# Rebased starting counts of six hand-written semaphores in the attention and RG-LRU phases, with their waits

A Trainium2 kernel in raw Bass, reviewed for correctness before it was run.

## The reference

~~~python
import math
import jax, jax.numpy as jnp
from jax import lax
import numpy as np
D_MODEL = 1024
BATCH = 1
SEQ = 1024
DEPTH = 2
A_HEADS = 8
A_HEAD_DIM = 64
A_WIDTH = A_HEADS * A_HEAD_DIM
IDX_HEADS = 8
IDX_DIM = 64
TOPK_MAX = 256
Q_BLOCK = 128
REL_BUCKETS = 32
REL_MAX_DIST = 128
B_HEADS = 4
B_KEY_DIM = 64
B_VAL_DIM = 128
B_KEY_WIDTH = B_HEADS * B_KEY_DIM
B_VAL_WIDTH = B_HEADS * B_VAL_DIM
GATE_RANK = 16
GATE_NORMALIZER = 16.0
GLA_CHUNK = 64
LRU_WIDTH = D_MODEL
LRU_BLOCKS = 4
LRU_BLOCK_DIM = LRU_WIDTH // LRU_BLOCKS
CONV_WIDTH = 4
LRU_C = 8.0
EPS = 1e-6
N_EVEN = (DEPTH + 1) // 2
N_ODD = DEPTH // 2
EVEN_SPLIT_SIZES = (
    A_WIDTH, A_WIDTH, A_WIDTH, A_WIDTH,
    IDX_HEADS * IDX_DIM, IDX_DIM, IDX_HEADS,
    B_KEY_WIDTH, B_KEY_WIDTH, B_VAL_WIDTH,
    B_VAL_WIDTH, GATE_RANK,
)
EVEN_IN = sum(EVEN_SPLIT_SIZES)
MIX_WIDTH_EVEN = A_WIDTH + B_VAL_WIDTH
kernel_name = "hybrid_dsa_gla_rglru_sandwich"
def split_points(sizes):
    pts, acc = [], 0
    for sz in sizes[:-1]:
        acc += sz
        pts.append(acc)
    return pts
def rmsnorm(x, w):
    xf = x.astype(jnp.float32)
    y = xf * lax.rsqrt(jnp.mean(xf * xf, axis=-1, keepdims=True) + EPS)
    return (y * w.astype(jnp.float32)).astype(x.dtype)
def t5_bucket(rel):
    n = jnp.maximum(rel, 0)
    max_exact = REL_BUCKETS // 2
    nf = jnp.maximum(n, 1).astype(jnp.float32)
    large = max_exact + (jnp.log(nf / max_exact) / math.log(REL_MAX_DIST / max_exact)
                         * (REL_BUCKETS - max_exact)).astype(jnp.int32)
    large = jnp.minimum(large, REL_BUCKETS - 1)
    return jnp.where(n < max_exact, n, large)
def dsa_attention(q, k, v, q_idx, k_idx, w_idx, rel_table):
    b, s, h, dh = q.shape
    topk = min(TOPK_MAX, s // 4)
    nblk = s // Q_BLOCK
    key_pos = jnp.arange(s)
    def to_blocks(t):
        return jnp.moveaxis(t.reshape(b, nblk, Q_BLOCK, *t.shape[2:]), 1, 0)
    def block_fn(args):
        qb, qib, wb, blk = args
        q_pos = blk * Q_BLOCK + jnp.arange(Q_BLOCK)
        causal = key_pos[None, :] <= q_pos[:, None]
        il = jnp.einsum('bthd,bsd->bths', qib, k_idx).astype(jnp.float32) * IDX_DIM ** -0.5
        score = jnp.einsum('bth,bths->bts', wb.astype(jnp.float32), jax.nn.relu(il))
        score = jnp.where(causal[None], score, -jnp.inf)
        _, idx = lax.top_k(score, topk)
        valid = idx <= q_pos[None, :, None]
        k_sel = jax.vmap(lambda kk, ii: kk[ii])(k, idx)
        v_sel = jax.vmap(lambda vv, ii: vv[ii])(v, idx)
        bias = rel_table[t5_bucket(q_pos[None, :, None] - idx)].astype(jnp.float32)
        logits = jnp.einsum('bthd,btkhd->bthk', qb, k_sel).astype(jnp.float32) * dh ** -0.5
        logits = logits + jnp.moveaxis(bias, -1, -2)
        logits = jnp.where(valid[:, :, None, :], logits, -jnp.inf)
        p = jax.nn.softmax(logits, axis=-1).astype(v.dtype)
        return jnp.einsum('bthk,btkhd->bthd', p, v_sel)
    outs = lax.map(block_fn, (to_blocks(q), to_blocks(q_idx), to_blocks(w_idx),
                              jnp.arange(nblk)))
    return jnp.moveaxis(outs, 0, 1).reshape(b, s, h, dh)
def gla_chunked(q, k, v, log_a):
    b, s, h, dk = q.shape
    dv = v.shape[-1]
    c = GLA_CHUNK
    n = s // c
    f32 = jnp.float32
    def chunk(t):
        return t.astype(f32).reshape(b, n, c, h, t.shape[-1])
    qc = chunk(q) * dk ** -0.5
    kc, vc, gc = chunk(k), chunk(v), chunk(log_a)
    G = jnp.cumsum(gc, axis=2)
    G_last = G[:, :, -1:]
    q_dec = qc * jnp.exp(G)
    k_dec = kc * jnp.exp(-G)
    k_tail = kc * jnp.exp(G_last - G)
    A = jnp.einsum('bnihd,bnjhd->bnhij', q_dec, k_dec)
    mask = jnp.tril(jnp.ones((c, c), dtype=bool))
    A = jnp.where(mask, A, 0.0)
    o_intra = jnp.einsum('bnhij,bnjhv->bnihv', A, vc)
    chunk_state = jnp.einsum('bnjhd,bnjhv->bnhdv', k_tail, vc)
    decay = jnp.exp(G_last[:, :, 0])
    def step(S, inp):
        d, u = inp
        return d[..., None] * S + u, S
    S0 = jnp.zeros((b, h, dk, dv), f32)
    _, S_prev = lax.scan(step, S0, (jnp.moveaxis(decay, 1, 0), jnp.moveaxis(chunk_state, 1, 0)))
    S_prev = jnp.moveaxis(S_prev, 0, 1)
    o_inter = jnp.einsum('bnihd,bnhdv->bnihv', q_dec, S_prev)
    return (o_intra + o_inter).reshape(b, s, h, dv)
def head_rmsnorm(o):
    of = o.astype(jnp.float32)
    return of * lax.rsqrt(jnp.mean(of * of, axis=-1, keepdims=True) + EPS)
def causal_dwconv(x, w, bias):
    s = x.shape[1]
    xp = jnp.pad(x, ((0, 0), (CONV_WIDTH - 1, 0), (0, 0)))
    y = xp[:, 0:s] * w[0]
    for j in range(1, CONV_WIDTH):
        y = y + xp[:, j:j + s] * w[j]
    return y + bias
def rglru(x, w_a, b_a, w_x, b_x, lam):
    b, s, w = x.shape
    xb = x.reshape(b, s, LRU_BLOCKS, LRU_BLOCK_DIM)
    r = jax.nn.sigmoid((jnp.einsum('bsnd,nde->bsne', xb, w_a).reshape(b, s, w) + b_a).astype(jnp.float32))
    i = jax.nn.sigmoid((jnp.einsum('bsnd,nde->bsne', xb, w_x).reshape(b, s, w) + b_x).astype(jnp.float32))
    log_a = -LRU_C * r * jax.nn.softplus(-lam.astype(jnp.float32))
    a = jnp.exp(log_a)
    mult = jnp.sqrt(-jnp.expm1(2.0 * log_a))
    u = mult * (i * x.astype(jnp.float32))
    def combine(e1, e2):
        a1, b1 = e1
        a2, b2 = e2
        return a1 * a2, a2 * b1 + b2
    _, hs = lax.associative_scan(combine, (a, u), axis=1)
    return hs.astype(x.dtype)
def setup_inputs(seed: int = 0) -> dict:
    key = jax.random.key(seed)
    ks = jax.random.split(key, 20)
    f32 = jnp.float32
    def nrm(k, shape, scale):
        return jax.random.normal(k, shape, f32) * scale
    u = jax.random.uniform(ks[16], (N_ODD, LRU_WIDTH), f32, 0.9, 0.999)
    a0 = u ** (1.0 / LRU_C)
    return {
        'x': nrm(ks[0], (BATCH, SEQ, D_MODEL), 1.0),
        'rel_bias': nrm(ks[1], (REL_BUCKETS, A_HEADS), 0.2),
        'pre_norm': 1.0 + nrm(ks[2], (DEPTH, D_MODEL), 0.05),
        'post_norm': 1.0 + nrm(ks[3], (DEPTH, D_MODEL), 0.05),
        'even_w_in': nrm(ks[4], (N_EVEN, D_MODEL, EVEN_IN), D_MODEL ** -0.5),
        'even_gate_w2': nrm(ks[5], (N_EVEN, GATE_RANK, B_KEY_WIDTH), GATE_RANK ** -0.5),
        'even_gate_b2': nrm(ks[6], (N_EVEN, B_KEY_WIDTH), 0.1),
        'even_w_out': nrm(ks[7], (N_EVEN, MIX_WIDTH_EVEN, D_MODEL), MIX_WIDTH_EVEN ** -0.5),
        'odd_w_in': nrm(ks[8], (N_ODD, D_MODEL, 2 * LRU_WIDTH), D_MODEL ** -0.5),
        'odd_conv_w': nrm(ks[9], (N_ODD, CONV_WIDTH, LRU_WIDTH), CONV_WIDTH ** -0.5),
        'odd_conv_b': nrm(ks[10], (N_ODD, LRU_WIDTH), 0.02),
        'odd_w_a': nrm(ks[11], (N_ODD, LRU_BLOCKS, LRU_BLOCK_DIM, LRU_BLOCK_DIM), LRU_BLOCK_DIM ** -0.5),
        'odd_b_a': nrm(ks[12], (N_ODD, LRU_WIDTH), 0.02),
        'odd_w_x': nrm(ks[13], (N_ODD, LRU_BLOCKS, LRU_BLOCK_DIM, LRU_BLOCK_DIM), LRU_BLOCK_DIM ** -0.5),
        'odd_b_x': nrm(ks[14], (N_ODD, LRU_WIDTH), 0.02),
        'odd_lambda': jnp.log(a0) - jnp.log1p(-a0),
        'odd_w_out': nrm(ks[15], (N_ODD, LRU_WIDTH, D_MODEL), LRU_WIDTH ** -0.5),
    }
def reference(x, rel_bias, pre_norm, post_norm, even_w_in, even_gate_w2, even_gate_b2,
              even_w_out, odd_w_in, odd_conv_w, odd_conv_b, odd_w_a, odd_b_a, odd_w_x,
              odd_b_x, odd_lambda, odd_w_out):
    b, s, _ = x.shape
    even_pts = split_points(EVEN_SPLIT_SIZES)
    for layer in range(DEPTH):
        h = rmsnorm(x, pre_norm[layer])
        if layer % 2 == 0:
            e = layer // 2
            proj = h @ even_w_in[e]
            (aq, ak, av, ag, iq, ik, iw, bq, bk, bv, bg, blr) = jnp.split(proj, even_pts, axis=-1)
            a_out = dsa_attention(
                aq.reshape(b, s, A_HEADS, A_HEAD_DIM),
                ak.reshape(b, s, A_HEADS, A_HEAD_DIM),
                av.reshape(b, s, A_HEADS, A_HEAD_DIM),
                iq.reshape(b, s, IDX_HEADS, IDX_DIM), ik,
                iw * IDX_HEADS ** -0.5, rel_bias)
            a_out = a_out.reshape(b, s, A_WIDTH) * jax.nn.silu(ag)
            gate_logit = (blr @ even_gate_w2[e] + even_gate_b2[e]).astype(jnp.float32)
            log_a = jax.nn.log_sigmoid(gate_logit) / GATE_NORMALIZER
            g_out = gla_chunked(
                bq.reshape(b, s, B_HEADS, B_KEY_DIM),
                bk.reshape(b, s, B_HEADS, B_KEY_DIM),
                bv.reshape(b, s, B_HEADS, B_VAL_DIM),
                log_a.reshape(b, s, B_HEADS, B_KEY_DIM))
            g_out = head_rmsnorm(g_out).reshape(b, s, B_VAL_WIDTH).astype(x.dtype) * jax.nn.silu(bg)
            mix = jnp.concatenate([a_out, g_out], axis=-1) @ even_w_out[e]
        else:
            o = layer // 2
            proj = h @ odd_w_in[o]
            xr, g = jnp.split(proj, [LRU_WIDTH], axis=-1)
            xr = causal_dwconv(xr, odd_conv_w[o], odd_conv_b[o])
            hr = rglru(xr, odd_w_a[o], odd_b_a[o], odd_w_x[o], odd_b_x[o], odd_lambda[o])
            mix = (hr * jax.nn.silu(g)) @ odd_w_out[o]
        x = x + rmsnorm(mix, post_norm[layer])
    return x
_drawn_inputs = setup_inputs
def setup_inputs(seed=0):
    import zlib
    import numpy as np
    out = dict(_drawn_inputs(seed))
    spreads = {}
    factors = {'rel_bias': 3.087, 'odd_b_a': 22.387, 'odd_b_x': 8.0}
    for name, (base, spread) in spreads.items():
        noise = np.random.default_rng([zlib.crc32(name.encode()), seed]).standard_normal(out[name].shape)
        drawn = base * np.exp(spread * noise) if base else spread * noise
        out[name] = __import__('jax').numpy.asarray(drawn.astype(out[name].dtype))
    for name, factor in factors.items():
        out[name] = (out[name] * factor).astype(out[name].dtype)
    return out
~~~

## The kernel before

This version passed the check below.

Parts that the change does not touch are left out, as marked.

~~~python
from contextlib import ExitStack, contextmanager
import numpy as np
import concourse.bass as bass
from concourse import mybir
F32 = mybir.dt.float32
F32R = mybir.dt.float32r
BF16 = mybir.dt.bfloat16
I32 = mybir.dt.int32
ALU = mybir.AluOpType
ACT = mybir.ActivationFunctionType
P = 128
T = 1024
D = 1024
NT = T // P
KD = D // P
HALF = 512
A_HEADS, A_DIM = 8, 64
PAIRS = A_HEADS // 2
TOPK = 256
B_HEADS, B_KEY, B_VAL = 4, 64, 128
CHUNK = 64
NCH = T // CHUNK
RANK = 16
BUCKETS, MAX_DIST = 32, 128
NEAR = 2 * P
LRU_BLOCKS = 4
EPS = 1e-6
LRU_C = 8.0
NEG = -3.0e38
AQ, AK, AV, AG = 0, 512, 1024, 1536
IQ, IK, BQ, BV, BG, BLR = 2048, 2560, 2632, 3144, 3656, 4168
IW_BLR_AT = 96
QBS = list(range(TOPK // P, NT))
GROUPS = ([2, 5, 7], [3, 4, 6])
COL = {qb: n for n, qb in enumerate(GROUPS[0] + GROUPS[1])}
BITS = 31
LOGIT_SCALE = (A_DIM ** -0.5, 1.0)
# ... lines 38 to 55 left out
def build(nc, x, rel_bias, pre_norm, post_norm, even_w_in, even_gate_w2, gate_b2, even_w_out,
          odd_w_in, odd_channels, odd_w_a, odd_w_x, odd_w_out, near_buckets, out):
    ctx = ExitStack()
    KB = 1024
    BASE = 16512
# ... lines 61 to 64 left out
    def dram(name, shape):
        return nc.dram_tensor(name, shape, F32).ap()
    def sem(name):
        return ctx.enter_context(nc.semaphore(name))
# ... lines 69 to 117 left out
    SM = R1 + 40 * KB + 256
# ... lines 119 to 193 left out
    ps = ctx.enter_context(nc.psum_tensor("ps", [P, 8, HALF], F32))
# ... lines 195 to 202 left out
    C_BQK, C_BV, C_AG, C_BG, C_AV, C_PAIR, C_WOE, C_ODD, C_WOO = 4, 8, 12, 16, 20, 24, 32, 40, 56
    def dst_slot(c):
        return c % 2 if C_PAIR <= c < C_WOE else c % 4
    Q_IQ, Q_MIX, Q_IW, Q_BQK, Q_BV, Q_AG, Q_BG, Q_GATE, Q_AV, Q_PAIR = 0, 8, 10, 11, 19, 35, 43, 51, 55, 71
# ... lines 207 to 236 left out
    near_ready, s_full, s_masked, max_ready, exp_done = (sem(n) for n in ("near_ready", "s_full", "s_masked", "max_ready", "exp_done"))
    turn_full, turn_out, pv_done, out_done = sem("turn_full"), sem("turn_out"), sem("pv_done"), sem("out_done")
    gt_in = [sem("gt_in0"), sem("gt_in1")]
    g_back_in, sig_done, silu_done, mixT_full, mix_done = (sem(n) for n in ("g_back_in", "sig_done", "silu_done", "mixT_full", "mix_done"))
    row_in, units_begun = sem("row_in"), sem("units_begun")
    ms_hi, ms_lo, mix_full, post_rms, post_done, x1_ready = (sem(n) for n in ("ms_hi", "ms_lo", "mix_full", "post_rms", "post_done", "x1_ready"))
    x1_in, x1_out = [sem("x1_in0"), sem("x1_in1")], [sem("x1_out0"), sem("x1_out1")]
    rms1_ready, h1_ready, h1_turned, h1h_done, h1l_done = (sem(n) for n in ("rms1_ready", "h1_ready", "h1_turned", "h1h_done", "h1l_done"))
    par_in, lam_1, lam_3 = sem("par_in"), sem("lam_1"), sem("lam_3")
    gw_in, gw_hi, gw_lo, gw_used = sem("gw_in"), sem("gw_hi"), sem("gw_lo"), sem("gw_used")
    xr_ready, conv_done, xch_done, xcl_done = sem("xr_ready"), sem("conv_done"), sem("xch_done"), sem("xcl_done")
    odd_full, xr_pad, sgg_done, silu_g_done = sem("odd_full"), sem("xr_pad"), sem("sgg_done"), sem("silu_g_done")
    gate_full, gate_sig, decay_done, tanh_done, ratio_done, mult_done, y_done = (
        sem(n) for n in ("gate_full", "gate_sig", "decay_done", "tanh_done", "ratio_done", "mult_done", "y_done"))
    x2_in, o2_out = [sem("x2_in0"), sem("x2_in1")], [sem("o2_out0"), sem("o2_out1")]
    ys_hi, ys_lo, mix2_full, post2_rms, post2_done, x2_ready = (sem(n) for n in ("ys_hi", "ys_lo", "mix2_full", "post2_rms", "post2_done", "x2_ready"))
    dve_step, act_step, pool_step, pe_step = sem("dve_step"), sem("act_step"), sem("pool_step"), sem("pe_step")
    S_BANK = [2, 4]
    def keys(qb):
        return max(NEAR, (qb + 1) * P)
    UNITS = [(e, qb) for e in range(2) for qb in range(NT)]
# ... lines 258 to 263 left out
    NU, NG = len(UNITS), len(TURNS)
    block = ctx.enter_context(nc.Block())
    @block.sync
    def _(sp):
# ... lines 268 to 330 left out
        load_raw(C_PAIR + 1)
        for p in range(PAIRS):
            load_raw(C_PAIR + 2 * p + 2)
            load_raw(C_PAIR + 2 * p + 3)
# ... lines 335 to 337 left out
                for hf in range(2):
                    sp.wait_ge(gate_out[hf], 16 * KD)
            sp.wait_ge(proj_free, Q_PAIR + 4 * p + 4)
            for e in range(2):
                if p:
                    sp.wait_ge(s_full, NU * (p - 1) + NT * (e + 1))
                src = slice(64 * e, 64 * e + 64)
                for dst, half in ((qS[0:64, e, :], stH[src, 0, :]), (qS[64:P, e, :], stL[src, 0, :]),
                                  (kSH[0:64, e, :], stH[src, 1, :]), (kSH[64:P, e, :], stH[src, 1, :]),
                                  (kSL[0:64, e, :], stL[src, 1, :]), (kSL[64:P, e, :], stL[src, 1, :])):
                    sp.dma_start(dst.bitcast(F32), half.bitcast(F32)).then_inc(stacked[e], 16)
                if p:
                    sp.wait_ge(near_ready, NU * (p - 1) + NT * (e + 1))
                sp.dma_start(near[:, e, :], bass.AP(tensor=bias_d.tensor, offset=(2 * p + e) * P * 3 * P + P - 1,
                                                    ap=[[3 * P - 1, P], [1, NEAR]])).then_inc(near_in[e], 16)
        for k in range(2, KD):
            load_raw(C_WOE + k)
        load_raw(C_ODD)
        load_raw(C_ODD + 1)
        sp.wait_ge(out_done, PAIRS * NU)
        sp.dma_start(g_back[:, :, :], gla_d.rearrange("(t p) n -> p t n", p=P)).then_inc(g_back_in, 16)
        sp.dma_start(wpost[:, :], row(post_norm[0])).then_inc(row_in, 16)
        for e in range(2):
            sp.wait_ge(stacked[e], 96 * PAIRS)
        for k in range(KD):
            if k >= 2:
                sp.wait_ge(silu_done, k - 1)
            sp.dma_start(gt[:, k % 2, :], gate_d[k]).then_inc(gt_in[k % 2], 16)
        sp.wait_ge(mix_done, KD)
        sp.dma_start(wpre1[:, :], row(pre_norm[1])).then_inc(row_in, 16)
        for t in range(NT + 2):
            if t < NT:
                if t >= 2:
                    sp.wait_ge(x1_out[t % 2], 16 * (t // 2))
                    sp.wait_ge(h1_ready, t - 1)
                sp.dma_start(xt1[:, t % 2, :], x[0, t * P:(t + 1) * P, :]).then_inc(x1_in[t % 2], 16)
            if t >= 1 and t - 1 < NT:
                u = t - 1
                sp.wait_ge(x1_ready, u + 1)
# ... lines 377 to 383 left out
        load_gates(0)
        for n in range(LRU_BLOCKS):
            for j in range(4):
                c = C_ODD + 4 * n + j + 2
                load_raw(c)
            if n + 1 < LRU_BLOCKS:
                sp.wait_ge(gw_lo, n + 1)
                load_gates(n + 1)
# ... lines 392 to 405 left out
    def _(pool):
# ... lines 407 to 478 left out
        def near_bias(p, u):
            e, qb = UNITS[u]
            w = min(NEAR, (qb + 1) * P)
            if u % NT == 0:
                pool.wait_ge(near_in[e], 16 * p + 16)
            pool.wait_ge(s_masked, NU * p + u + 1)
            dst = mask_of(qb)[:, (qb + 1) * P - w:]
            pool.tensor_tensor(dst, nearm[:, qb, NEAR - w:NEAR], near[:, e, NEAR - w:NEAR], ALU.add).then_inc(near_ready, 1)
        with rounds(pool, PAIRS - 1) as p:
            for u in range(NU):
                near_bias(p, u)
                if u == 0:
                    low_pair(C_PAIR + 2 * p + 2, 0)
                if u == 4:
                    low_pair(C_PAIR + 2 * p + 3, 1)
        for u in range(NU):
            near_bias(PAIRS - 1, u)
            if u % 2:
                low(C_WOE + u // 2)
# ... lines 498 to 514 left out
        def odd_weights(n, last):
            low_odd(C_ODD + 4 * n + 2, 2)
            low_odd(C_ODD + 4 * n + 3, 3)
            low_gates(n)
            if not last:
                low_odd(C_ODD + 4 * n + 4, 0)
                low_odd(C_ODD + 4 * n + 5, 1)
        with rounds(pool, LRU_BLOCKS - 1) as n:
            odd_weights(n, False)
        odd_weights(LRU_BLOCKS - 1, True)
        for k in range(KD):
            low(C_WOO + k)
        for t in range(NT):
            pool.wait_ge(ys_hi, t + 1)
            if t >= 2:
                pool.wait_ge(mix2_full, t - 1)
            pool.tensor_tensor(ysL[:, t % 2, :, :], y[:, :, t * P:(t + 1) * P], ysH[:, t % 2, :, :].bitcast(F32),
                               ALU.subtract).then_inc(ys_lo, 1)
    @block.scalar
    def _(act):
        def high(c):
            act.wait_ge(raw_in[c % 2], 16 * (c // 2 + 1))
            if C_WOE <= c < C_ODD or c >= C_WOO:
                k = c - (C_WOE if c < C_ODD else C_WOO)
                if c < C_ODD:
                    act.wait_ge(proj_full, Q_PAIR + 4 * PAIRS)
                else:
                    act.wait_ge(odd_full, 2 + 8 * LRU_BLOCKS)
                act.activation((woH if c < C_ODD else w2oH)[:, k, :], raw_row[:, c % 2, :], ACT.Copy).then_inc(w_hi, 1)
                return
            if 4 <= c < C_PAIR + 2:
                act.wait_ge(proj_full, used_up(c - 4))
            act.activation(wH[:, dst_slot(c), :, :], raw[:, c % 2, :, :], ACT.Copy).then_inc(w_hi, 1)
        steps = Tally(act_step)
        def own(ins):
            steps(ins)
            act.wait_ge(act_step, steps.n)
        def square(t, tile, ss, junk):
            own(act.activation(junk[:, :], tile, ACT.Square, accum_out=ss[:, t:t + 1]))
        def root(t, ss, done):
            act.activation(rms[:, t:t + 1], ss[:, t:t + 1], ACT.Sqrt, bias=epst, scale=1.0 / D).then_inc(done, 1)
        act.dma_start(reltab[:, :], rel_bias[:, :]).then_inc(w2_in, 16)
        act.dma_start(nbt[:, :], near_buckets[:, :]).then_inc(w2_in, 16)
        act.dma_start(b2, gate_b2).then_inc(w2_in, 16)
        act.wait_ge(const_done, 3)
        def norm0(t):
            act.wait_ge(x_in[t % 2], 16 * (t // 2 + 1))
# ... lines 562 to 661 left out
                    act.wait_ge(o_out, u)
                act.activation(g_nat[:, u, :], ps[:, b, :], ACT.Copy)
                for h in range(B_HEADS):
                    ins = act.activation(gjunk[:, h, :], ps[:, b, h * B_VAL:(h + 1) * B_VAL], ACT.Square,
                                         accum_out=gssq[:, u * B_HEADS + h:u * B_HEADS + h + 1])
                ins.then_inc(o_out, 1)
        act.wait_ge(o_out, NT)
        act.activation(grms, gssq, ACT.Sqrt, bias=epst, scale=1.0 / B_VAL).then_inc(o_out, 1)
        for s in range(2):
            high(C_AV + 2 * s + 2)
            high(C_AV + 2 * s + 3)
            for t in range(NT):
                q = Q_AV + NT * s + t
                act.wait_ge(proj_full, q + 1)
                act.activation(v[:, t, s * NEAR:(s + 1) * NEAR], ps[:, q % 2, 0:NEAR], ACT.Copy).then_inc(proj_free, 1)
        act.wait_ge(par_in, 16)
        own(act.activation(lam_e, lam, ACT.Abs))
        act.activation(lam_e, lam_e, ACT.Exp, scale=-1.0).then_inc(lam_1, 1)
        act.sem_inc(turn_out, 2)
        def split_pair(f):
            j, hf = divmod(f, 2)
            act.activation(stH[:, j, hf * HALF:(hf + 1) * HALF], ps[:, 0, :], ACT.Copy, scale=LOGIT_SCALE[j]).then_inc(proj_high, 1)
        for f in range(4):
            act.wait_ge(proj_full, Q_PAIR + f + 1)
            split_pair(f)
        def high_pair(c, s, p):
            act.wait_ge(raw_in[s], 16 * (C_PAIR // 2 + p + 2))
            act.wait_ge(proj_full, Q_PAIR + 2 * (c - C_PAIR - 1))
            act.activation(wH[:, s, :, :], raw[:, s, :, :], ACT.Copy).then_inc(w_hi, 1)
        def attention(p, last):
            for u in range(NU + 1):
                if u < NU:
                    e, qb = UNITS[u]
                    w = (qb + 1) * P
                    act.wait_ge(max_ready, NU * p + u + 1)
                    act.activation(prob[:, u % 2, 0:w], prob[:, u % 2, 0:w], ACT.Exp, bias=nmx[:, u % 2:u % 2 + 1],
                                   accum_out=lsum[:, u % 4:u % 4 + 1]).then_inc(exp_done, 1)
                    if last and u % 2:
                        high(C_WOE + u // 2)
                    if not last and u == 0:
                        high_pair(C_PAIR + 2 * p + 2, 0, p)
                    if not last and u == 4:
                        high_pair(C_PAIR + 2 * p + 3, 1, p)
                if not last and u >= 4 and u % 4 == 0:
                    f = u // 4 - 1
                    if f == 0:
                        for e in range(2):
                            act.wait_ge(stacked[e], 96 * p + 96)
                    act.wait_ge(proj_full, Q_PAIR + 4 * p + 4 + f + 1)
                    split_pair(f)
                if u:
                    for g in per_unit[u - 1]:
                        first, m = TURNS[g]
                        act.wait_ge(turn_full, 2 + NG * p + g + 1)
                        act.wait_ge(pv_done, NG * p + g + 1)
                        act.activation(pT[:, g % 2, 0:m * P], ps[:, (1, 6)[g % 2], 0:m * P], ACT.Copy).then_inc(turn_out, 1)
        with rounds(act, PAIRS - 1) as p:
            attention(p, False)
        attention(PAIRS - 1, True)
        for k in range(KD):
            act.wait_ge(gt_in[k % 2], 16 * (k // 2 + 1))
            if k >= 2:
                act.wait_ge(mix_done, k - 1)
            act.activation(sg[:, k % 2, :], gt[:, k % 2, :], ACT.Sigmoid).then_inc(sig_done, 1)
        high(C_ODD)
        high(C_ODD + 1)
        act.wait_ge(mix_done, KD)
        def split_mix(t):
            if t >= 2:
                act.wait_ge(mix_full, t - 1)
            act.activation(msH[:, t % 2, :, :], mixT[:, :, t * P:(t + 1) * P], ACT.Copy).then_inc(ms_hi, 1)
        split_mix(0)
        split_mix(1)
        for t in range(NT + 1):
            if t < NT:
                b = S_BANK[t % 2]
                act.wait_ge(mix_full, t + 1)
                own(act.activation(junk2[:, :].rearrange("p (b w) -> p b w", b=2), ps[:, b:b + 2, :], ACT.Square, accum_out=ssq[:, t:t + 1]))
                root(t, ssq, post_rms)
                if t + 2 < NT:
                    split_mix(t + 2)
                act.wait_ge(x1_ready, t + 1)
                square(t, xt1[:, t % 2, :], ssq, junk2)
                root(t, ssq, rms1_ready)
            if t:
                u = t - 1
                act.wait_ge(h1_turned, u + 1)
                act.activation(h1H[:, :, u * P:(u + 1) * P], ps[:, 6:8, :].rearrange("p b (k n) -> p (b k) n", n=P),
                               ACT.Copy).then_inc(h1h_done, 1)
        act.wait_ge(xr_pad, 1)
        def high_odd(c, s, n):
            act.wait_ge(odd_full, 2 * (c - C_ODD - 2))
            act.activation(wH[:, s, :, :], raw[:, s % 2, :, :], ACT.Copy).then_inc(w_hi, 1)
        def odd_block(n, last):
            act.wait_ge(raw_in[0], 16 * (2 * n + C_ODD // 2 + 2))
            high_odd(C_ODD + 4 * n + 2, 2, n)
            act.wait_ge(raw_in[1], 16 * (2 * n + C_ODD // 2 + 2))
            high_odd(C_ODD + 4 * n + 3, 3, n)
            act.wait_ge(gw_in, 32 * n + 32)
            act.wait_ge(gate_full, 4 * n)
            act.activation(gwH[:, :, :, :], gw_raw[:, :, :, :], ACT.Copy).then_inc(gw_hi, 1)
            for j in range(2):
                for hf in range(2):
                    act.wait_ge(odd_full, 2 + 8 * n + 2 * j + hf + 1)
                    act.wait_ge(conv_done, 2 * n + j)
                    act.activation(xr[:, 3 + hf * HALF:3 + (hf + 1) * HALF], ps[:, hf, :], ACT.Copy).then_inc(xr_ready, 1)
                act.wait_ge(conv_done, 2 * n + j + 1)
                act.activation(xcH[:, j, :], xc[:, j, :], ACT.Copy).then_inc(xch_done, 1)
            if not last:
                act.wait_ge(raw_in[0], 16 * (2 * n + C_ODD // 2 + 3))
                high_odd(C_ODD + 4 * n + 4, 0, n)
            for j in range(2):
                act.wait_ge(y_done, 2 * n + j + 1)
                for hf in range(2):
                    act.wait_ge(odd_full, 2 + 8 * n + 4 + 2 * j + hf + 1)
                    act.activation(silu_g[:, j, hf * HALF:(hf + 1) * HALF], ps[:, hf, :], ACT.Sigmoid).then_inc(sgg_done, 1)
                if not last and j == 0:
                    act.wait_ge(raw_in[1], 16 * (2 * n + C_ODD // 2 + 3))
                    high_odd(C_ODD + 4 * n + 5, 1, n)
            for j in range(2):
                J = 2 * n + j
                act.wait_ge(y_done, J + 2)
                for g, dst, bias in ((0, t_r, bias_a), (1, t_i, bias_x)):
                    act.wait_ge(gate_full, 4 * n + 2 * j + g + 1)
                    b = S_BANK[g]
                    act.activation(dst[:, :].rearrange("p (b w) -> p b w", b=2), ps[:, b:b + 2, :], ACT.Sigmoid,
                                   bias=bias[:, bass.ds(J, 1)]).then_inc(gate_sig, 1)
                act.wait_ge(gate_sig, 4 * n + 2 * j + 1)
                act.activation(t_a[:, :], t_r[:, :], ACT.Exp, scale=lam_n[:, bass.ds(J, 1)]).then_inc(decay_done, 1)
                act.activation(t_t[:, :], t_r[:, :], ACT.Tanh, scale=lam_p[:, bass.ds(J, 1)]).then_inc(tanh_done, 1)
                act.wait_ge(ratio_done, J + 1)
                act.activation(t_r[:, :], t_t[:, :], ACT.Sqrt).then_inc(mult_done, 1)
        act.wait_ge(lam_3, 1)
        with rounds(act, LRU_BLOCKS - 1) as n:
            odd_block(n, False)
        odd_block(LRU_BLOCKS - 1, True)
        for k in range(KD):
            high(C_WOO + k)
        act.wait_ge(y_done, KD + 2)
        def split_y(t):
            if t >= 2:
                act.wait_ge(mix2_full, t - 1)
            act.activation(ysH[:, t % 2, :, :], y[:, :, t * P:(t + 1) * P], ACT.Copy).then_inc(ys_hi, 1)
        split_y(0)
        split_y(1)
        for t in range(NT):
            b = S_BANK[t % 2]
            act.wait_ge(mix2_full, t + 1)
            own(act.activation(junk3[:, :].rearrange("p (b w) -> p b w", b=2), ps[:, b:b + 2, :], ACT.Square, accum_out=ssq[:, t:t + 1]))
            root(t, ssq, post2_rms)
            if t + 2 < NT:
                split_y(t + 2)
    @block.vector
    def _(dve):
        steps = Tally(dve_step)
        def own(ins):
            steps(ins)
            dve.wait_ge(dve_step, steps.n)
        dve.sem_inc(s_masked, NT)
        dve.sem_inc(silu_g_done, 2)
        dve.sem_inc(y_done, 2)
        dve.wait_ge(small_in, 16)
        for t in range(NT + 1):
            if t < NT:
                dve.wait_ge(rms_ready, t + 1)
                own(dve.reciprocal(rstd[:, t:t + 1], rms[:, t:t + 1]))
                if t >= 2:
                    dve.wait_ge(h_turned, t - 1)
                dve.scalar_tensor_tensor(hn0[:, t % 2, :], xt0[:, t % 2, :], rstd[:, t:t + 1], wpre0[:, :],
                                         ALU.mult, ALU.mult).then_inc(h_ready, 1)
            if t:
                u = t - 1
                dve.wait_ge(hh_done, u + 1)
                b = S_BANK[u % 2]
                toks = slice(u * P, (u + 1) * P)
                dve.tensor_tensor(hL[:, :, toks], ps[:, b:b + 2, :].rearrange("p b (k n) -> p (b k) n", n=P),
                                  hH[:, :, toks].bitcast(F32), ALU.subtract).then_inc(hl_done, 1)
        for c in range(4):
            for hf in range(2):
# ... lines 841 to 969 left out
            j, hf = divmod(f, 2)
            cols = slice(hf * HALF, (hf + 1) * HALF)
            dve.scalar_tensor_tensor(stL[:, j, cols], ps[:, 0, :], LOGIT_SCALE[j], stH[:, j, cols].bitcast(F32),
                                     ALU.mult, ALU.subtract).then_inc(proj_free, 1)
        for f in range(4):
            dve.wait_ge(proj_high, Q_IW + f + 1)
            low_pair_result(f)
        dve.wait_ge(gla_out, 16 * NT)
        def attention(p, last):
            for u in range(NU + 2):
                s = u % 2
                if u < NU:
                    e, qb = UNITS[u]
                    w = (qb + 1) * P
                    banks, wb = pieces(w)
                    b = S_BANK[s]
                    dve.wait_ge(s_full, NU * p + u + 1)
                    dve.wait_ge(near_ready, NU * p + u + 1)
                    ends = per_unit[u - 2][-1] + 1 if u >= 2 else (per_unit[u - 2][-1] + 1 - NG)
                    dve.wait_ge(turn_full, 2 + NG * p + ends)
                    dve.sem_inc(units_begun, 1)
                    dve.tensor_tensor_reduce(out=prob[:, s, 0:w].rearrange("p (b w) -> p b w", b=banks),
                                             in0=ps[:, b:b + banks, 0:wb],
                                             in1=mask_of(qb).rearrange("p (b w) -> p b w", b=banks),
                                             scale=1.0, scalar=NEG, op0=ALU.add, op1=ALU.max,
                                             accum_out=mx[:, s:s + 1]).then_inc(s_masked, 1)
                    dve.wait_ge(s_masked, NT + NU * p + u + 1)
                    dve.tensor_scalar(nmx[:, s:s + 1], mx[:, s:s + 1], -1.0, None, ALU.mult).then_inc(max_ready, 1)
                if not last and u >= 5 and u % 4 == 1 and u // 4 - 1 < 4:
                    f = u // 4 - 1
                    dve.wait_ge(proj_high, Q_IW + 4 + 4 * p + f + 1)
                    low_pair_result(f)
                if 1 <= u <= NU:
                    dve.wait_ge(exp_done, NU * p + u)
                    r = (u - 1) % 4
                    own(dve.reciprocal(rl[:, r:r + 1], lsum[:, r:r + 1]))
                if u >= 2:
                    e, qb = UNITS[u - 2]
                    r = (u - 2) % 4
                    dve.wait_ge(pv_done, 2 + NG * p + per_unit[u - 2][-1] + 1)
                    cols = a_nat[:, qb, :].rearrange("p (a e n) -> p a e n", e=2, n=A_DIM)[:, bass.ds(p, 1), e, :]
                    dve.tensor_scalar(cols, ps[:, 7:8, e * A_DIM:(e + 1) * A_DIM], rl[:, r:r + 1], None, ALU.mult).then_inc(out_done, 1)
        with rounds(dve, PAIRS - 1, (steps, NU)) as p:
            attention(p, False)
        attention(PAIRS - 1, True)
        for k in range(KD):
            dve.wait_ge(mixT_full, k + 1)
# ... lines 1017 to 1021 left out
        def after(t, full_rms, xt, tmp, x_in_sems, posts, xs, wait_out=None):
            b = S_BANK[t % 2]
            dve.wait_ge(full_rms, t + 1)
            own(dve.reciprocal(rstd[:, t:t + 1], rms[:, t:t + 1]))
            if wait_out is not None:
                wait_out()
            dve.scalar_tensor_tensor(tmp[:, t % 2, :].rearrange("p (b w) -> p b w", b=2), ps[:, b:b + 2, :], rstd[:, t:t + 1],
# ... lines 1029 to 1033 left out
        for t in range(NT + 1):
# ... lines 1035 to 1042 left out
            if t:
                u = t - 1
                dve.wait_ge(h1h_done, u + 1)
                toks = slice(u * P, (u + 1) * P)
                dve.tensor_tensor(h1L[:, :, toks], ps[:, 6:8, :].rearrange("p b (k n) -> p (b k) n", n=P),
                                  h1H[:, :, toks].bitcast(F32), ALU.subtract).then_inc(h1l_done, 1)
        dve.memset(xr[:, 0:3], 0.0).then_inc(xr_pad, 1)
        dve.wait_ge(mix_full, NT)
        with rounds(dve, LRU_BLOCKS, (steps, 2 * 3 + 2 * 5)) as n:
            for j in range(2):
                J = bass.ds(2 * n + j, 1)
                dve.wait_ge(xr_ready, 4 * n + 2 * j + 2)
                own(dve.tensor_scalar(xc[:, j, :], xr[:, 0:T], conv_w[:, J, 0], conv_b[:, J], ALU.mult, ALU.add))
                for i in range(1, 4):
                    ins = dve.scalar_tensor_tensor(xc[:, j, :], xr[:, i:i + T], conv_w[:, J, i], xc[:, j, :], ALU.mult, ALU.add)
                    if i < 3:
                        own(ins)
                    else:
                        ins.then_inc(conv_done, 1)
            for j in range(2):
                dve.wait_ge(xch_done, 2 * n + j + 1)
                dve.wait_ge(gate_full, 4 * n)
                dve.tensor_tensor(xcL[:, j, :], xc[:, j, :], xcH[:, j, :].bitcast(F32), ALU.subtract).then_inc(xcl_done, 1)
            for j in range(2):
                for hf in range(2):
                    cols = slice(hf * HALF, (hf + 1) * HALF)
                    dve.wait_ge(sgg_done, 4 * n + 2 * j + hf + 1)
                    dve.tensor_tensor(silu_g[:, j, cols], ps[:, hf, :], silu_g[:, j, cols], ALU.mult).then_inc(silu_g_done, 1)
            for j in range(2):
                dve.wait_ge(tanh_done, 2 * n + j + 1)
                own(dve.tensor_scalar(t_r[:, :], t_t[:, :], 1.0, None, ALU.add))
                own(dve.reciprocal(t_r[:, :], t_r[:, :]))
                dve.scalar_tensor_tensor(t_t[:, :], t_t[:, :], 2.0, t_r[:, :], ALU.mult, ALU.mult).then_inc(ratio_done, 1)
                dve.wait_ge(gate_sig, 4 * n + 2 * j + 2)
                own(dve.tensor_tensor(t_i[:, :], t_i[:, :], xc[:, j, :], ALU.mult))
                dve.wait_ge(mult_done, 2 * n + j + 1)
                own(dve.tensor_tensor(t_i[:, :], t_i[:, :], t_r[:, :], ALU.mult))
                dve.wait_ge(decay_done, 2 * n + j + 1)
                yt = y[:, bass.ds(2 * n + j, 1), :].rearrange("p a n -> p (a n)")
                own(dve.tensor_tensor_scan(yt, t_a[:, :], t_i[:, :], 0.0, ALU.mult, ALU.add))
                dve.tensor_tensor(yt, yt, silu_g[:, j, :], ALU.mult).then_inc(y_done, 1)
        dve.wait_ge(row_in, 48)
        for t in range(NT):
            def stored():
                if t >= 2:
                    dve.wait_ge(o2_out[t % 2], 16 * (t // 2))
            after(t, post2_rms, xt2, tmp2, x2_in, post2_done, x2_ready, stored)
    @block.tensor
    def _(pe):
        steps = Tally(pe_step)
        def own(ins):
            steps(ins)
            pe.wait_ge(pe_step, steps.n)
        def three(dst, lhs, rhs, k, nk):
            (lH, lL), (rH, rL) = lhs, rhs
            pe.matmul(dst, lH, rH, start=k == 0, stop=False)
            pe.matmul(dst, lH, rL, start=False, stop=False)
            return pe.matmul(dst, lL, rH, start=False, stop=k == nk - 1)
        def weights_first(bank, weights, hf, xs=(hH, hL), ks=range(KD)):
            cols = slice(hf * HALF, (hf + 1) * HALF)
            for k in ks:
                last = three(ps[:, bank, :], [w[:, k, :] for w in weights], [h[:, k, cols] for h in xs], k, KD)
            return last
        def column_chunk(c, s, q, parity):
            pe.wait_ge(w_lo, c + 1)
            for hf in range(2):
                pe.wait_ge(proj_free, q + hf - 1)
                weights_first((parity + hf) % 2, (wH[:, s], wL[:, s]), hf).then_inc(proj_full, 1)
        pe.sem_inc(pv_done, 2)
        pe.sem_inc(turn_full, 2)
        pe.wait_ge(w2_in, 48)
        pe.matmul(ps[0:A_HEADS, 7, 0:3 * P], reltab[:, :], nbt[:, :], start=True, stop=True).then_inc(bias_sum, 1)
        pe.wait_ge(const_done, 3)
        def turn_h(t, src, first_bank, full):
            for k in range(KD):
                last = pe.transpose(ps[:, first_bank + k // 4, k % 4 * P:(k % 4 + 1) * P], src[:, t % 2, k * P:(k + 1) * P], ident[:, :])
            last.then_inc(full, 1)
        for t in range(NT):
            pe.wait_ge(h_ready, t + 1)
            if t >= 2:
                pe.wait_ge(hl_done, t - 1)
            turn_h(t, hn0, S_BANK[t % 2], h_turned)
        for c in range(4):
            pe.wait_ge(w_lo, c + 1)
            for hf in range(2):
                q = Q_IQ + 2 * c + hf
                pe.wait_ge(hl_done, 4 * hf + 4)
                if q >= 2:
                    pe.wait_ge(proj_free, q - 1)
# ... lines 1132 to 1241 left out
        def attention(p, last_pair):
            for u in range(NU + 2):
                if u < NU:
                    e, qb = UNITS[u]
                    if qb == 0:
                        pe.wait_ge(stacked[e], 96 * p + 96)
                    pe.wait_ge(s_masked, NT + NU * p + u - 1)
                    stacked_product(S_BANK[u % 2], keys(qb), qS[:, e, qb * P:(qb + 1) * P], kSH[:, e, :], kSL[:, e, :]).then_inc(s_full, 1)
                if 1 <= u <= NU:
                    pe.wait_ge(exp_done, NU * p + u)
                    for g in per_unit[u - 1]:
                        first, m = TURNS[g]
                        pe.wait_ge(turn_out, NG * p + g + 1)
                        for i in range(m):
                            last = pe.transpose(ps[:, (1, 6)[g % 2], i * P:(i + 1) * P],
                                                prob[:, (u - 1) % 2, (first + i) * P:(first + i + 1) * P], ident[:, :])
                        last.then_inc(turn_full, 1)
                if u >= 2:
                    e, qb = UNITS[u - 2]
                    for g in per_unit[u - 2]:
                        first, m = TURNS[g]
                        pe.wait_ge(turn_out, 2 + NG * p + g + 1)
                        if first == 0:
                            pe.wait_ge(out_done, NU * p + u - 2)
                        for i in range(m):
                            kb = first + i
                            vals = v[:, kb, bass.ds(p * P, P)] if last_pair is False else v[:, kb, p * P:(p + 1) * P]
                            last = pe.matmul(ps[:, 7, 0:P], pT[:, g % 2, i * P:(i + 1) * P], vals, start=kb == 0, stop=kb == qb)
                        last.then_inc(pv_done, 1)
                if not last_pair and 1 <= u <= NU:
                    f, part = divmod(u - 1, 4)
                    if part == 0:
                        if f % 2 == 0:
                            pe.wait_ge(w_lo, C_PAIR + 2 * p + 3 + f // 2)
                        pe.wait_ge(proj_free, Q_PAIR + 4 * p + 4 + f)
                    last = pair_part(f, part, 0)
                    if part == 3:
                        last.then_inc(proj_full, 1)
        with rounds(pe, PAIRS - 1) as p:
            attention(p, False)
        attention(PAIRS - 1, True)
        pe.wait_ge(out_done, PAIRS * NU)
        for k in range(KD):
            if k == KD // 2:
                pe.wait_ge(g_back_in, 16)
            if k >= 2:
                pe.wait_ge(mix_done, k - 1)
            src = a_nat if k < KD // 2 else g_back
            kk = k % (KD // 2)
            for t in range(NT):
                last = pe.transpose(ps[:, S_BANK[k % 2] + t // 4, t % 4 * P:(t % 4 + 1) * P], src[:, t, kk * P:(kk + 1) * P], ident[:, :])
            last.then_inc(mixT_full, 1)
        pe.wait_ge(mix_done, KD)
        pe.wait_ge(w_lo, C_ODD)
        def out_tile(t, s, mh, ml, woh, wol, lo_done, freed, full):
            pe.wait_ge(lo_done, t + 1)
            if freed is not None:
                pe.wait_ge(freed, t - 1)
            for hf in range(2):
                cols = slice(hf * HALF, (hf + 1) * HALF)
                for k in range(KD):
                    last = three(ps[:, S_BANK[s] + hf, :], (mh[:, s, k, :], ml[:, s, k, :]), (woh[:, k, cols], wol[:, k, cols]), k, KD)
            last.then_inc(full, 1)
        def turn_h1(t, s):
            pe.wait_ge(h1_ready, t + 1)
            pe.wait_ge(h1l_done, t)
            for k in range(KD):
                last = pe.transpose(ps[:, 6 + k // 4, k % 4 * P:(k % 4 + 1) * P], hn1[:, s, k * P:(k + 1) * P], ident[:, :])
            last.then_inc(h1_turned, 1)
        even = (msH, msL, woH, woL, ms_lo)
        out_tile(0, 0, *even, None, mix_full)
        out_tile(1, 1, *even, None, mix_full)
        turn_h1(0, 0)
        with rounds(pe, (NT - 2) // 2) as i:
            for s in range(2):
                out_tile(2 * i + s + 2, s, *even, post_done, mix_full)
                turn_h1(2 * i + s + 1, 1 - s)
        turn_h1(NT - 1, 1)
        pe.sem_inc(odd_full, 2)
        pe.wait_ge(post_done, NT)
        pe.wait_ge(h1l_done, NT)
        with rounds(pe, LRU_BLOCKS) as n:
            for m in range(4):
                pe.wait_ge(w_lo, C_ODD + 4 * n + m + 1)
                for hf in range(2):
                    if m in (1, 2):
                        pe.wait_ge(xr_ready, 4 * n + 2 * m - 2 + hf + 1)
                    else:
                        pe.wait_ge(silu_g_done, 4 * n + (1 if m == 0 else 3) + hf)
                    weights_first(hf, (wH[:, m], wL[:, m]), hf, xs=(h1H, h1L)).then_inc(odd_full, 1)
            pe.wait_ge(xcl_done, 2 * n + 2)
            pe.wait_ge(gw_lo, n + 1)
            for j in range(2):
                for g in range(2):
                    if j == 1:
                        pe.wait_ge(gate_sig, 4 * n + g + 1)
                    else:
                        pe.wait_ge(gate_sig, 4 * n)
                    for hf in range(2):
                        cols = slice(hf * HALF, (hf + 1) * HALF)
                        for k in range(2):
                            last = three(ps[:, S_BANK[g] + hf, :],
                                         (gwH[:, g, k, j * P:(j + 1) * P], gwL[:, g, k, j * P:(j + 1) * P]),
                                         (xcH[:, k, cols], xcL[:, k, cols]), k, 2)
                    last.then_inc(gate_full, 1)
        pe.wait_ge(w_lo, C_WOO + KD)
        odd = (ysH, ysL, w2oH, w2oL, ys_lo)
        out_tile(0, 0, *odd, None, mix2_full)
        out_tile(1, 1, *odd, None, mix2_full)
        with rounds(pe, (NT - 2) // 2) as i:
            for s in range(2):
                out_tile(2 * i + s + 2, s, *odd, post2_done, mix2_full)
    ctx.close()
_WHOLE = ["x", "rel_bias", "pre_norm", "post_norm", "even_w_in", "even_gate_w2", "even_w_out", "odd_w_in",
          "odd_w_a", "odd_w_x", "odd_w_out"]
def laid_out(inputs):
    arrays = {name: np.ascontiguousarray(inputs[name]) for name in _WHOLE}
# ... lines 1359 to 1379 left out
def kernel(**inputs):
# ... lines 1381 to 1385 left out
    for name, a in arrays.items():
        feeds[f"in_{name}"] = a
        args[name] = nc.dram_tensor(f"in_{name}", a.shape, mybir.dt.from_np(a.dtype), kind="ExternalInput").ap()
    args["out"] = nc.dram_tensor("out_0", (1, T, D), F32, kind="ExternalOutput").ap()
# ... lines 1390 to 1393 left out
~~~

## The change

The change gives `out_done`, `conv_done`, `gate_sig` and `gate_full` a starting credit of one, and raises the credits of `turn_full` from 2 to 3 and of `odd_full` from 2 to 5. Every wait on these semaphores moves up by the same amount, so each still stands for the same finished work. The result is that first-trip waits, which used to ask for a count of zero, now ask for a positive one. The first `turn_h1` call drops its zero wait, since nothing precedes it.

~~~diff
--- before.py
+++ after.py
@@ -353,9 +353,9 @@
         for k in range(2, KD):
             load_raw(C_WOE + k)
         load_raw(C_ODD)
         load_raw(C_ODD + 1)
-        sp.wait_ge(out_done, PAIRS * NU)
+        sp.wait_ge(out_done, 1 + PAIRS * NU)
         sp.dma_start(g_back[:, :, :], gla_d.rearrange("(t p) n -> p t n", p=P)).then_inc(g_back_in, 16)
         sp.dma_start(wpost[:, :], row(post_norm[0])).then_inc(row_in, 16)
         for e in range(2):
             sp.wait_ge(stacked[e], 96 * PAIRS)
@@ -538,9 +538,9 @@
                 k = c - (C_WOE if c < C_ODD else C_WOO)
                 if c < C_ODD:
                     act.wait_ge(proj_full, Q_PAIR + 4 * PAIRS)
                 else:
-                    act.wait_ge(odd_full, 2 + 8 * LRU_BLOCKS)
+                    act.wait_ge(odd_full, 5 + 8 * LRU_BLOCKS)
                 act.activation((woH if c < C_ODD else w2oH)[:, k, :], raw_row[:, c % 2, :], ACT.Copy).then_inc(w_hi, 1)
                 return
             if 4 <= c < C_PAIR + 2:
                 act.wait_ge(proj_full, used_up(c - 4))
@@ -677,8 +677,9 @@
         act.wait_ge(par_in, 16)
         own(act.activation(lam_e, lam, ACT.Abs))
         act.activation(lam_e, lam_e, ACT.Exp, scale=-1.0).then_inc(lam_1, 1)
         act.sem_inc(turn_out, 2)
+        act.sem_inc(gate_sig, 1)
         def split_pair(f):
             j, hf = divmod(f, 2)
             act.activation(stH[:, j, hf * HALF:(hf + 1) * HALF], ps[:, 0, :], ACT.Copy, scale=LOGIT_SCALE[j]).then_inc(proj_high, 1)
         for f in range(4):
@@ -711,9 +712,9 @@
                     split_pair(f)
                 if u:
                     for g in per_unit[u - 1]:
                         first, m = TURNS[g]
-                        act.wait_ge(turn_full, 2 + NG * p + g + 1)
+                        act.wait_ge(turn_full, 3 + NG * p + g + 1)
                         act.wait_ge(pv_done, NG * p + g + 1)
                         act.activation(pT[:, g % 2, 0:m * P], ps[:, (1, 6)[g % 2], 0:m * P], ACT.Copy).then_inc(turn_out, 1)
         with rounds(act, PAIRS - 1) as p:
             attention(p, False)
@@ -749,45 +750,45 @@
                 act.activation(h1H[:, :, u * P:(u + 1) * P], ps[:, 6:8, :].rearrange("p b (k n) -> p (b k) n", n=P),
                                ACT.Copy).then_inc(h1h_done, 1)
         act.wait_ge(xr_pad, 1)
         def high_odd(c, s, n):
-            act.wait_ge(odd_full, 2 * (c - C_ODD - 2))
+            act.wait_ge(odd_full, 3 + 2 * (c - C_ODD - 2))
             act.activation(wH[:, s, :, :], raw[:, s % 2, :, :], ACT.Copy).then_inc(w_hi, 1)
         def odd_block(n, last):
             act.wait_ge(raw_in[0], 16 * (2 * n + C_ODD // 2 + 2))
             high_odd(C_ODD + 4 * n + 2, 2, n)
             act.wait_ge(raw_in[1], 16 * (2 * n + C_ODD // 2 + 2))
             high_odd(C_ODD + 4 * n + 3, 3, n)
             act.wait_ge(gw_in, 32 * n + 32)
-            act.wait_ge(gate_full, 4 * n)
+            act.wait_ge(gate_full, 1 + 4 * n)
             act.activation(gwH[:, :, :, :], gw_raw[:, :, :, :], ACT.Copy).then_inc(gw_hi, 1)
             for j in range(2):
                 for hf in range(2):
-                    act.wait_ge(odd_full, 2 + 8 * n + 2 * j + hf + 1)
-                    act.wait_ge(conv_done, 2 * n + j)
+                    act.wait_ge(odd_full, 5 + 8 * n + 2 * j + hf + 1)
+                    act.wait_ge(conv_done, 1 + 2 * n + j)
                     act.activation(xr[:, 3 + hf * HALF:3 + (hf + 1) * HALF], ps[:, hf, :], ACT.Copy).then_inc(xr_ready, 1)
-                act.wait_ge(conv_done, 2 * n + j + 1)
+                act.wait_ge(conv_done, 1 + 2 * n + j + 1)
                 act.activation(xcH[:, j, :], xc[:, j, :], ACT.Copy).then_inc(xch_done, 1)
             if not last:
                 act.wait_ge(raw_in[0], 16 * (2 * n + C_ODD // 2 + 3))
                 high_odd(C_ODD + 4 * n + 4, 0, n)
             for j in range(2):
                 act.wait_ge(y_done, 2 * n + j + 1)
                 for hf in range(2):
-                    act.wait_ge(odd_full, 2 + 8 * n + 4 + 2 * j + hf + 1)
+                    act.wait_ge(odd_full, 5 + 8 * n + 4 + 2 * j + hf + 1)
                     act.activation(silu_g[:, j, hf * HALF:(hf + 1) * HALF], ps[:, hf, :], ACT.Sigmoid).then_inc(sgg_done, 1)
                 if not last and j == 0:
                     act.wait_ge(raw_in[1], 16 * (2 * n + C_ODD // 2 + 3))
                     high_odd(C_ODD + 4 * n + 5, 1, n)
             for j in range(2):
                 J = 2 * n + j
                 act.wait_ge(y_done, J + 2)
                 for g, dst, bias in ((0, t_r, bias_a), (1, t_i, bias_x)):
-                    act.wait_ge(gate_full, 4 * n + 2 * j + g + 1)
+                    act.wait_ge(gate_full, 1 + 4 * n + 2 * j + g + 1)
                     b = S_BANK[g]
                     act.activation(dst[:, :].rearrange("p (b w) -> p b w", b=2), ps[:, b:b + 2, :], ACT.Sigmoid,
                                    bias=bias[:, bass.ds(J, 1)]).then_inc(gate_sig, 1)
-                act.wait_ge(gate_sig, 4 * n + 2 * j + 1)
+                act.wait_ge(gate_sig, 1 + 4 * n + 2 * j + 1)
                 act.activation(t_a[:, :], t_r[:, :], ACT.Exp, scale=lam_n[:, bass.ds(J, 1)]).then_inc(decay_done, 1)
                 act.activation(t_t[:, :], t_r[:, :], ACT.Tanh, scale=lam_p[:, bass.ds(J, 1)]).then_inc(tanh_done, 1)
                 act.wait_ge(ratio_done, J + 1)
                 act.activation(t_r[:, :], t_t[:, :], ACT.Sqrt).then_inc(mult_done, 1)
@@ -817,8 +818,10 @@
         def own(ins):
             steps(ins)
             dve.wait_ge(dve_step, steps.n)
         dve.sem_inc(s_masked, NT)
+        dve.sem_inc(out_done, 1)
+        dve.sem_inc(conv_done, 1)
         dve.sem_inc(silu_g_done, 2)
         dve.sem_inc(y_done, 2)
         dve.wait_ge(small_in, 16)
         for t in range(NT + 1):
@@ -985,9 +988,9 @@
                     b = S_BANK[s]
                     dve.wait_ge(s_full, NU * p + u + 1)
                     dve.wait_ge(near_ready, NU * p + u + 1)
                     ends = per_unit[u - 2][-1] + 1 if u >= 2 else (per_unit[u - 2][-1] + 1 - NG)
-                    dve.wait_ge(turn_full, 2 + NG * p + ends)
+                    dve.wait_ge(turn_full, 3 + NG * p + ends)
                     dve.sem_inc(units_begun, 1)
                     dve.tensor_tensor_reduce(out=prob[:, s, 0:w].rearrange("p (b w) -> p b w", b=banks),
                                              in0=ps[:, b:b + banks, 0:wb],
                                              in1=mask_of(qb).rearrange("p (b w) -> p b w", b=banks),
@@ -1060,9 +1063,9 @@
                     else:
                         ins.then_inc(conv_done, 1)
             for j in range(2):
                 dve.wait_ge(xch_done, 2 * n + j + 1)
-                dve.wait_ge(gate_full, 4 * n)
+                dve.wait_ge(gate_full, 1 + 4 * n)
                 dve.tensor_tensor(xcL[:, j, :], xc[:, j, :], xcH[:, j, :].bitcast(F32), ALU.subtract).then_inc(xcl_done, 1)
             for j in range(2):
                 for hf in range(2):
                     cols = slice(hf * HALF, (hf + 1) * HALF)
@@ -1072,9 +1075,9 @@
                 dve.wait_ge(tanh_done, 2 * n + j + 1)
                 own(dve.tensor_scalar(t_r[:, :], t_t[:, :], 1.0, None, ALU.add))
                 own(dve.reciprocal(t_r[:, :], t_r[:, :]))
                 dve.scalar_tensor_tensor(t_t[:, :], t_t[:, :], 2.0, t_r[:, :], ALU.mult, ALU.mult).then_inc(ratio_done, 1)
-                dve.wait_ge(gate_sig, 4 * n + 2 * j + 2)
+                dve.wait_ge(gate_sig, 1 + 4 * n + 2 * j + 2)
                 own(dve.tensor_tensor(t_i[:, :], t_i[:, :], xc[:, j, :], ALU.mult))
                 dve.wait_ge(mult_done, 2 * n + j + 1)
                 own(dve.tensor_tensor(t_i[:, :], t_i[:, :], t_r[:, :], ALU.mult))
                 dve.wait_ge(decay_done, 2 * n + j + 1)
@@ -1108,9 +1111,10 @@
             for hf in range(2):
                 pe.wait_ge(proj_free, q + hf - 1)
                 weights_first((parity + hf) % 2, (wH[:, s], wL[:, s]), hf).then_inc(proj_full, 1)
         pe.sem_inc(pv_done, 2)
-        pe.sem_inc(turn_full, 2)
+        pe.sem_inc(turn_full, 3)
+        pe.sem_inc(gate_full, 1)
         pe.wait_ge(w2_in, 48)
         pe.matmul(ps[0:A_HEADS, 7, 0:3 * P], reltab[:, :], nbt[:, :], start=True, stop=True).then_inc(bias_sum, 1)
         pe.wait_ge(const_done, 3)
         def turn_h(t, src, first_bank, full):
@@ -1261,9 +1265,9 @@
                     for g in per_unit[u - 2]:
                         first, m = TURNS[g]
                         pe.wait_ge(turn_out, 2 + NG * p + g + 1)
                         if first == 0:
-                            pe.wait_ge(out_done, NU * p + u - 2)
+                            pe.wait_ge(out_done, 1 + NU * p + u - 2)
                         for i in range(m):
                             kb = first + i
                             vals = v[:, kb, bass.ds(p * P, P)] if last_pair is False else v[:, kb, p * P:(p + 1) * P]
                             last = pe.matmul(ps[:, 7, 0:P], pT[:, g % 2, i * P:(i + 1) * P], vals, start=kb == 0, stop=kb == qb)
@@ -1279,9 +1283,9 @@
                         last.then_inc(proj_full, 1)
         with rounds(pe, PAIRS - 1) as p:
             attention(p, False)
         attention(PAIRS - 1, True)
-        pe.wait_ge(out_done, PAIRS * NU)
+        pe.wait_ge(out_done, 1 + PAIRS * NU)
         for k in range(KD):
             if k == KD // 2:
                 pe.wait_ge(g_back_in, 16)
             if k >= 2:
@@ -1303,9 +1307,10 @@
                     last = three(ps[:, S_BANK[s] + hf, :], (mh[:, s, k, :], ml[:, s, k, :]), (woh[:, k, cols], wol[:, k, cols]), k, KD)
             last.then_inc(full, 1)
         def turn_h1(t, s):
             pe.wait_ge(h1_ready, t + 1)
-            pe.wait_ge(h1l_done, t)
+            if not (isinstance(t, int) and t == 0):
+                pe.wait_ge(h1l_done, t)
             for k in range(KD):
                 last = pe.transpose(ps[:, 6 + k // 4, k % 4 * P:(k % 4 + 1) * P], hn1[:, s, k * P:(k + 1) * P], ident[:, :])
             last.then_inc(h1_turned, 1)
         even = (msH, msL, woH, woL, ms_lo)
@@ -1316,9 +1321,9 @@
             for s in range(2):
                 out_tile(2 * i + s + 2, s, *even, post_done, mix_full)
                 turn_h1(2 * i + s + 1, 1 - s)
         turn_h1(NT - 1, 1)
-        pe.sem_inc(odd_full, 2)
+        pe.sem_inc(odd_full, 5)
         pe.wait_ge(post_done, NT)
         pe.wait_ge(h1l_done, NT)
         with rounds(pe, LRU_BLOCKS) as n:
             for m in range(4):
@@ -1333,11 +1338,11 @@
             pe.wait_ge(gw_lo, n + 1)
             for j in range(2):
                 for g in range(2):
                     if j == 1:
-                        pe.wait_ge(gate_sig, 4 * n + g + 1)
+                        pe.wait_ge(gate_sig, 1 + 4 * n + g + 1)
                     else:
-                        pe.wait_ge(gate_sig, 4 * n)
+                        pe.wait_ge(gate_sig, 1 + 4 * n)
                     for hf in range(2):
                         cols = slice(hf * HALF, (hf + 1) * HALF)
                         for k in range(2):
                             last = three(ps[:, S_BANK[g] + hf, :],
~~~

## The check

The check is the build for the chip, then a run in the instruction-level simulator with its race detector on. The run must end, and the outputs must be finite and agree with the reference within bounds. The ways it can end:

A. it passes
B. a data race: two accesses to the same memory (SBUF, PSUM or DRAM) that nothing orders, a PSUM bank conflict among them
C. a semaphore race: a wait that different increments can meet, or an increment or clear that is not ordered with a wait and can change what the wait sees
D. deadlock or hang: instructions wait on each other for ever, whether the build finds the cycle, the simulator stops, or the run times out
E. NaN or inf turns up in an output or on the way
F. wrong values: finite, but they differ from the reference by more than the check allows
G. a read of memory that was never written or still holds another tile's data, or an access out of bounds
H. the build refuses the kernel: no space, an operand or instruction that the hardware rules do not allow, or a check of the builder such as low-precision accumulation
I. the chip stops the program with an error

## The review, before the run

The change touches only semaphore arithmetic. Operands, tiles, banks and numerics stay as they were in the version that passed. The questions are whether each wait moved by exactly the change in credit, whether a new positive wait can block, and whether any credit is unordered with the increments that follow it.

**`odd_full`, credit 2 to 5.** This is the least obvious one, because one wait had no visible base before.
- `high_odd` waited for `2 * (c - C_ODD - 2)` against a credit of 2, so it needed 2(c−C_ODD)−6 real matmul groups. It now waits for `3 + 2 * (c - C_ODD - 2)` against 5, which is the same number.
- That number is right. Slot reuse needs chunk c−4 finished, which is 2(c−4−C_ODD+1) = 2(c−C_ODD)−6 increments.
- In block n, slot 0 (chunk 4n+4) waits for 7+8n, which is 2+8n real. Slot 1 (chunk 4n+5) waits for 9+8n, which is 4+8n real.
- The two consumer waits in `odd_block` and `5 + 8 * LRU_BLOCKS` in `high` all move by 3.

**New blocking on ScalarE.** At n = 0 the first `high_odd` used to wait for 0 and now waits for 3, so it needs `pe.sem_inc(odd_full, 5)`.
- ScalarE arrives there after `act.wait_ge(xr_pad, 1)`. VectorE raises `xr_pad` only after all eight h1 tiles, and those needed PE's last `turn_h1`.
- PE's `sem_inc` comes straight after `turn_h1(NT - 1, 1)`, so no cycle forms.
- The second wait, 5, is also met by the credit alone.

**`turn_full`, credit 2 to 3.** ScalarE waits for `3 + NG * p + g + 1` and VectorE for `3 + NG * p + ends`.
- On pair 0, if the last unit (qb = 7) takes two turns, `ends` is −2 for u = 0 and 0 for u = 1. The waits are then 1 and 3, both met by the credit.
- Later trips need the same transposes as before.

**`out_done`, credit 1 from VectorE.**
- PE's `1 + NU * p + u - 2` starts at 1 for p = 0, u = 2, and the credit meets it. At u = 3 it is 2, which needs the first output evacuated from bank 7, as before.
- Both end waits are `1 + PAIRS * NU`, on SP before the `g_back` load and on PE before the mix transposes. All 64 evacuations are still required.

**`conv_done`, credit 1 from VectorE.** The waits `1 + 2 * n + j` and `1 + 2 * n + j + 1` protect the overwrite of `xr` and the read of `xc`. Both moved by one.

**`gate_full`, credit 1 from PE.** The `gwH` overwrite and the `xcL` overwrite both wait for `1 + 4 * n`. The sigmoid waits for `1 + 4 * n + 2 * j + g + 1`. All three moved by one.

**`gate_sig`, credit 1 from ScalarE.**
- The ScalarE wait before `Exp`, the VectorE wait before `t_i` and both PE waits moved by one.
- PE at n = 0, j = 0 now needs 1. ScalarE gives it before attention, long before PE arrives.

**Order of credits and increments.** Each credit is issued by the engine whose later instructions raise the same semaphore, and ahead of them in program order. `s_masked`, `pv_done`, `turn_out` and `y_done` already used this pattern. No second engine joins any counter, so no wait becomes ambiguous.

**`turn_h1`.** Only the literal call `turn_h1(0, 0)` skips the wait, and that wait was for 0. The calls inside `rounds` start at t = 1 and keep `h1l_done >= t`, so banks 6 and 7 are still protected.

**Builder.** The forms `1 + 4 * n` and `3 + NG * p + ...` match the existing `2 + NG * p + ...` expressions on loop values. Credits of up to 8 were already issued by `sem_inc`.

**Least trusted place.** A wait on one of the six semaphores inside an omitted section would now be too weak. Every visible wait on them is adjusted. The hidden sections appear to guard their buffers through `w_hi`, `gw_hi`, `gw_lo` and similar counters.

Chances: A 92%, B 2%, C 2%, D 2%, E 0.3%, F 0.7%, G 0.3%, H 0.6%, I 0.1%.

Forecast: A.

## The result

The version passed the check.

## Which parts matter

Each of these was run through the same check:

- the change without its part at lines 765 to 789 (from `act.wait_ge(odd_full, 2 + 8 * n + 2 * j + hf + 1)`) of the kernel before: failed with a data race ("PsumBankConflict: PSUM bank conflict (core 0): Activation READ(ps) and the earlier PE WRITE(ps) both use PSUM bank 0, partitions 0-31, and nothing orders them: the earlier instruction is PE instruction #3668 and engine Activation is only synchronized with PE instructions through #3661. Two engines may not access one 2048-byte PSUM bank within the same 32-partition quadrant at the same time, reads included and whether or not their bytes overlap (here partitions 0-127 on PE and 0-127 on Activation): the bank is one single-ported RAM per partition and the h")
- the change without its part at lines 1076 to 1265 (from `dve.wait_ge(gate_sig, 4 * n + 2 * j + 2)`) of the kernel before: failed with a data race ("PsumBankConflict: PSUM bank conflict (core 0): PE WRITE(ps) and the earlier DVE READ(ps) both use PSUM bank 7, partitions 0-31, and nothing orders them: the earlier instruction is DVE instruction #563 and engine PE is only synchronized with DVE instructions through #561. Two engines may not access one 2048-byte PSUM bank within the same 32-partition quadrant at the same time, reads included and whether or not their bytes overlap (here partitions 0-127 on DVE and 0-127 on PE): the bank is one single-ported RAM per partition and the hardware does not arbit")
- the change without its part at lines 1283 to 1339 (from `pe.wait_ge(out_done, PAIRS * NU)`) of the kernel before: deadlocked ("DeadlockException: Deadlock detected! / simulate(): machine quiescent with 42 timeline(s) still parked — deadlock: /   core 0 I-2012: parked on SemWait { wait: SyncWait { sync_type: semaphore, id: 200, ant_name: Some("odd_full"), wait_mode: sem_ge_reg, wait_value: None, wait_reg: Some("Activation_tmp_2009") }, receive_overhead_ns: 8 }")

## Why

The change holds because, in the code printed, every wait on the six counters moves by exactly what its starting credit moved. Each wait therefore still stands for the same finished work. Three runs with a part left out show what a mismatch did here: waits left low on `odd_full` and `out_done` gave PSUM conflicts, and the low credit of `odd_full` gave a deadlock.

**`odd_full`, waits too low.** PE now gives `pe.sem_inc(odd_full, 5)`, and ScalarE's copies wait for `5 + 8 * n + 2 * j + hf + 1`. At n = 0, j = 0, hf = 0 that is 6: the credit plus one real matmul group into bank 0.
- The first run kept credit 5 but left the old wait, which is 3 there. The credit alone meets it, so the copy out of `ps[:, hf, :]` can run before or during PE's write.
- The simulator reported that kind of conflict: "Activation READ(ps) and the earlier PE WRITE(ps) both use PSUM bank 0".
- The left-out part also held waits on `conv_done`, `gate_full` and `gate_sig`. Its two `gate_full`-guarded sigmoids read `S_BANK` pairs 2–3 and 4–5, so bank 0 points to the `odd_full` waits.

**`odd_full`, credit too low.** The third run left the credit at 2 under the raised waits.
- In ScalarE's code order, the second `high_odd` call comes before the copies that raise `xr_ready`. At n = 0 that call waits for `3 + 2 * (c - C_ODD - 2)` = 5, which with credit 2 needs three real groups.
- PE's m = 0 chunk gives two, making 4. PE's next group, at m = 1, first waits for `xr_ready` ≥ 1.
- ScalarE waits for PE's third group while PE waits for ScalarE's copy. The tool names an Activation-register wait on `odd_full`; that it is this call follows from the count, not from the message.
- With credit 5 the wait is met without any group, as 2 was met by 2 before the change (chunk C_ODD + 3: old wait 2, old credit 2).

**`out_done` and bank 7.** VectorE gives one credit, and PE waits for `1 + NU * p + u - 2` before it restarts bank 7.
- At p = 0, u = 3 the wait is 2, so the first evacuation must be finished.
- Under the old wait the value is 1, which the credit meets, and PE can overwrite bank 7 while VectorE still reads it. The second run reported "PE WRITE(ps) and the earlier DVE READ(ps) both use PSUM bank 7".
- That part also held PE's `turn_full` and `gate_full` credits and VectorE's `gate_sig` wait. What those would have done is not shown, since the run stopped at the conflict.

**Other counters.** `conv_done`, `gate_full` and `gate_sig` each gain 1 in the credit and in every printed wait, and `turn_full` gains 1 in both. Each credit precedes the real increments in its own engine's program order. `turn_h1(0, 0)` drops only a wait for 0.

**What the evidence does not settle.** No counter was left out alone, so the separate effects of slips in `conv_done`, `gate_full`, `gate_sig` and `turn_full` are not run. Nor are slips in SP's end wait or ScalarE's `gwH` wait. The third run also left PE's final `out_done` wait one short, and it ended on `odd_full`, not on a race there. So that run does not show this wait's last count to be needed. No run varied the omitted lines.

## On a chip

A pass shows that the modelled run ended in order and agreed with the reference; it does not show the chip's timing, and none of this was run on a chip. The Trainium skill's "PSUM — Partial Sum Buffer" says the hardware does not arbitrate a bank collision but reports an error and can return wrong data, so the order of accesses to banks 0 and 7 rests on counted waits there too.

## The review in hindsight

The forecast was right. The deciding step was converting waits into real increments instead of only comparing constants, above all for `odd_full`: `high_odd` had no visible base, and the review derived 2(c−C_ODD)−6 from slot reuse and got the same figure before and after.

Its line "The second wait, 5, is also met by the credit alone" concerns the wait at which, by the count, the third run deadlocked. It did not say how far the credit could fall short: PE's m = 0 chunk adds two groups, but PE's third group waits on `xr_ready`, which ScalarE raises only after that call. Adding that would have shown that a credit below 3 already deadlocks at this wait.

Its `out_done` count, "At u = 3 it is 2, which needs the first output evacuated from bank 7", names the kind of ordering whose absence the second run reported. Its worry about omitted sections was fair, and the pass gave no sign of a missed wait.

## What to carry to other kernels

When a counter's starting credit changes, turn each wait into "real increments needed" before and after, on the first trip of each loop and on later ones, and require equality. A wait left low can let an engine into a PSUM bank still in use, as the runs here showed for `odd_full` and `out_done`; a credit left low can deadlock, as one run showed for `odd_full`. Where the credit must meet all or part of a wait, look at what the waiting engine does next and whether the other engine needs it first.
